# A change to a kernel

A Trainium2 kernel in raw Bass. Each change is traced through the code before it is run; then its result is given, and at the end why.

## The inputs

From the reference program:

~~~python
D_MODEL = 1024
BATCH = 1
SEQ = 1024
DEPTH = 2
DEC_BATCH = 8
DEC_SEQ = 4
PAST_LEN = 8192
PAGE_SIZE = 128
MIX_WIDTH = D_MODEL
MLA_DIM = MIX_WIDTH // 2
RWKV_DIM = MIX_WIDTH // 4
CONV_DIM = MIX_WIDTH - MLA_DIM - RWKV_DIM
MLA_HEADS = 8
MLA_V_DIM = MLA_DIM // MLA_HEADS
MLA_NOPE_DIM = 64
MLA_ROPE_DIM = 32
MLA_Q_RANK = 192
MLA_KV_RANK = 128
ROPE_THETA = 10000.0
ATTN_SCALE = (MLA_NOPE_DIM + MLA_ROPE_DIM) ** -0.5
Q_BLOCK = 128
RWKV_HEAD_DIM = 64
RWKV_HEADS = RWKV_DIM // RWKV_HEAD_DIM
DECAY_LORA = 64
ICLR_LORA = 64
GATE_LORA = 128
GN_EPS = 64e-5
CONV_WIDTH = 3
MLA_PROJ = MLA_Q_RANK + MLA_KV_RANK + MLA_ROPE_DIM
RWKV_PROJ = 3 * RWKV_DIM + DECAY_LORA + ICLR_LORA + GATE_LORA
CONV_PROJ = 3 * CONV_DIM
IN_COLS = MLA_PROJ + RWKV_PROJ + CONV_PROJ
N_GROUPS = 4
EXPERTS_PER_GROUP = 8
N_EXPERTS = N_GROUPS * EXPERTS_PER_GROUP
TOP_K = 2
EXPERT_FF = 256
MOE_BLOCK = 128
ALPHA = (2 * DEPTH) ** 0.25
BETA = (8 * DEPTH) ** -0.25
LN_EPS = 1e-5
RMS_EPS = 1e-6
~~~

The reference program's inputs, by name, type and shape:

~~~text
x_prompt: float32 [1, 1024, 1024]
x_sample: float32 [8, 4, 1024]
cache_ckv: float32 [2, 640, 128, 128]
cache_krope: float32 [2, 640, 128, 32]
state_wkv: float32 [2, 8, 4, 64, 64]
state_shift: float32 [2, 8, 1024]
state_conv: float32 [2, 8, 2, 256]
page_table: int32 [8, 64]
ln_in_g: float32 [1024]
ln_in_b: float32 [1024]
w_in: float32 [2, 1024, 2144]
g_qn: float32 [2, 192]
w_uq: float32 [2, 192, 8, 96]
g_kvn: float32 [2, 128]
w_uk: float32 [2, 128, 8, 64]
w_uv: float32 [2, 128, 8, 64]
mu_shift: float32 [2, 1024]
w0: float32 [2, 256]
w_decay: float32 [2, 64, 256]
a0: float32 [2, 256]
w_iclr: float32 [2, 64, 256]
w_gate_out: float32 [2, 128, 256]
k_k: float32 [2, 256]
k_a: float32 [2, 256]
r_k: float32 [2, 4, 64]
lnx_g: float32 [2, 256]
lnx_b: float32 [2, 256]
conv_w: float32 [2, 3, 256]
w_out: float32 [2, 1024, 1024]
ln1_g: float32 [2, 1024]
ln1_b: float32 [2, 1024]
w_group_router: float32 [2, 1024, 4]
b_group_router: float32 [2, 4]
w_expert_router: float32 [2, 1024, 32]
b_expert_router: float32 [2, 32]
w_exp_gate: float32 [2, 32, 1024, 256]
w_exp_up: float32 [2, 32, 1024, 256]
w_exp_down: float32 [2, 32, 256, 1024]
ln2_g: float32 [2, 1024]
ln2_b: float32 [2, 1024]
~~~

## The kernel

This version passes the check below. Parts that the changes do not touch are left out, as marked.

~~~python
from contextlib import ExitStack
import math
import numpy as np
import concourse.bass as bass
from concourse import mybir
F32 = mybir.dt.float32
I32 = mybir.dt.int32
ACT = mybir.ActivationFunctionType
ALU = mybir.AluOpType
AX = mybir.AxisListType
ds = bass.ds
L, D, P = 2, 1024, 128
SEQ, NB, NT = 1024, 8, 4
NPT = SEQ // P
TILES = NPT + 1
WS = NB * NT
TOK = SEQ + WS
# ... lines 18 to 20 left out
MLA = QR + KR + RR
RW, CV = 1024, 768
NF = (RW + CV) // P
COLS = MLA + RW + CV
RH = 4
SCALE = (64 + 32) ** -0.5
ALPHA = (2 * L) ** 0.25
NE, FF, BLK = 32, 256, 64
assert (2 * TOK - 2) // BLK <= NE
CAP = NE * P
# ... lines 31 to 37 stand in the diff
DECAY = -0.5 * float(np.exp(-0.5))
ROUNDS = 3
CH = P // 2
LEAD = 2
LAST1, LAST2 = 4, 6
OUT_ORDER = list(range(NPT - 1)) + [NPT, NPT - 1]
# ... lines 44 to 54 left out
C_OWN, C_TO_A = C_MH + 1, C_MH + 1 + NE
C_ROW = C_TO_A + NE
C_SEG = C_ROW + 1
C_SEG4 = C_SEG + 2 * P
C_QUAD = C_SEG4 + WS
C_END = C_QUAD + 1
NCB = -(-TOK // BLK)
Q_COL, Q_BLK, Q_FIRST = 0, P, P + NCB - 1
Q_TOK = Q_FIRST + NE
Q_END = Q_TOK + 2 * TILES
def routing_constants():
# ... lines 66 to 68 left out
    c[:, Q_FIRST:Q_FIRST + NE] = P * np.arange(NE)
    tok = np.arange(P)[:, None] + P * np.arange(TILES)[None]
    c[:, Q_TOK:Q_END] = np.tile(tok - NOROW, (1, 2))
# ... lines 72 to 75 left out
R_END = 868
def constants():
# ... lines 78 to 104 left out
    c[:, C_VALID:C_VALID + TILES] = tok < TOK
# ... lines 106 to 109 left out
    c[:, C_QUAD] = 4 * NOROW + i // 32
    c[:, C_ROW] = i
# ... lines 112 to 114 left out
def rope_tables():
# ... lines 116 to 119 left out
    t[:TOK, 0:16] = t[:TOK, 16:32] = np.cos(ang)
    t[:TOK, 32:48] = -np.sin(ang)
    t[:TOK, 48:64] = np.sin(ang)
# ... lines 123 to 126 left out
class Track:
    def __init__(self, sem):
        self.sem, self.count, self.made = sem, {}, 0
    def plan(self, stage, steps):
        for s in steps:
            assert (stage, s) not in self.count, (stage, s)
            self.count[stage, s] = len(self.count) + 1
    def at(self, stage, step):
        return self.count[stage, step]
    def mark(self, stage, step):
        self.made += 1
        assert self.count[stage, step] == self.made, (stage, step, self.count[stage, step], self.made)
        return 1
PE_PROJ = ("h0 h1 h2 h3 F0.0 F0.1 F0.2 F0.3 F0.4 h4 F0.5 F0.6 F0.7 F0.8 h5 F0.9 F0.10 F0.11 h6 F0.12 F0.13 h7 M0 M1 M2 M3 h8 "
           + " ".join(f"F1.{f}" for f in range(NF)) + " M4 M5 M6 M7 Ft M8 Fs").split()
ACT_PROJ = ("n0 n1 n2 h0 n3 h1 n4 h2 n5 h3 n6 h4 n7 F0.8 n8 h5 F0.9 F0.10 F0.11 h6 F0.12 F0.13 h7 M0 M1 M2 M3 h8 "
            + " ".join(f"F1.{f}" for f in range(8, NF)) + " M4 M5 M6 M7 Ft M8 Fs").split()
# ... lines 144 to 157 left out
DVE_S0 = ("2ssx 1sq1 1rr1 2sg 2kk 1sq2 1rr2 1off1 1off2 1off3 1wt 2rows 1vm 1u0 1um 2kkx 2logs 1y 1st0 1hnx 1conv 1z 1yn 2qn 2qr 2kk2 2rkv 2kn 2gramD 2gram23 2sq0 "
# ... lines 159 to 162 left out
DVE_SEAM = ("1off2 2sg 2ssx 2kk 1off3 1z 2rows 1wt 1u0 1st0 1conv 1u1 1st1 1y 2kkx 2logs 2qr 2kk2 2rkv").split()
# ... lines 164 to 166 left out
DVE_S1 = "sg ssx kk rows".split()
POOL_S1 = "rstd kkn".split()
def plan(T):
    heads, three = range(NH), range(3)
    T["dve"].plan("init", ["zero", "idx"])
    for l in range(L + 1):
# ... lines 173 to 240 left out
        for n in range(TILES):
# ... lines 242 to 248 left out
            T["dve"].plan(("out", l, n), ["h0"])
            if n == TILES - 1:
                T["dve"].plan(("route", l), ["E6"])
            T["dve"].plan(("out", l, n), ["h1", "v", "x"])
            T["pool"].plan(("out", l, n), ["rstd"])
# ... lines 254 to 260 stand in the diff
        for p in range(NE):
            T["pe"].plan(("moe", l), ([f"dn{p - 1}"] if p else []) + [f"hT{p}"] + ([f"gu{p + 1}"] if p + 1 < NE else []))
            T["act"].plan(("moe", l), ([f"dn{p - 1}"] if p else []) + [f"hT{p}"] + ([f"gu{p + 1}"] if p + 1 < NE else []))
            T["dve"].plan(("moe", l), ([f"yb{p - 1}"] if p else []) + ([f"hid{p + 1}"] if p + 1 < NE else []) + ([f"xT{p + 3}"] if p + 3 < NE else []))
        T["pe"].plan(("moe", l), [f"dn{NE - 1}"])
        T["act"].plan(("moe", l), [f"dn{NE - 1}"])
        T["dve"].plan(("moe", l), [f"yb{NE - 1}"])
def build(nc, a, o, scratch):
    with ExitStack() as ctx:
        def sem(name):
            return ctx.enter_context(nc.semaphore(name))
        T = {n: Track(sem(n + "_done")) for n in "pe act dve pool pe_a act_a dve_a pool_a pe_b act_b dve_b pe_s act_s dve_s".split()}
        plan(T)
        pe_m, act_m, dve_m, pool_m, pe_a, act_a, dve_a, pool_a, pe_b, act_b, dve_b, pe_s, act_s, dve_s = T.values()
        three, four = range(3), range(4)
        consts_in, zero_out = sem("consts_in"), sem("zero_out")
        x_in, y_out, ya_in = ([sem(f"{n}{u}") for u in three] for n in ("x_in", "y_out", "ya_in"))
        lnr_in, state_in, w_mix_in, window_in = (sem(n) for n in ("lnr_in", "state_in", "w_mix_in", "window_in"))
        w_in_s = [sem(f"w_in_s{j}") for j in range(5)]
        pd_out, pm_out = [sem(f"pd_out{u}") for u in four], [sem(f"pm_out{u}") for u in range(2)]
        xs_in, cv_in, row_in, rows_out, st_out = (sem(n) for n in ("xs_in", "cv_in", "row_in", "rows_out", "st_out"))
        mixA_out, mixS_out, mixC_out = sem("mixA_out"), sem("mixS_out"), sem("mixC_out")
        ckv_in, kr_in = [sem(f"ckv_in{u}") for u in four], [sem(f"kr_in{u}") for u in range(2)]
        rcst_in, w_out_s, ln1_in, mixT_in, hx_in, x_out = sem("rcst_in"), sem("w_out_s"), sem("ln1_in"), [sem(f"mixT_in{u}") for u in three], [sem(f"hx_in{u}") for u in three], sem("x_out")
        xb_in, yb_out = [sem("xb_in0"), sem("xb_in1")], sem("yb_out")
        guA_in, dnA_in = ([sem(f"{n}A_in{u}") for u in range(A_SLOTS)] for n in ("gu", "dn"))
        guB_in, dnB_in = ([sem(f"{n}B_in{u}") for u in range(B_SLOTS)] for n in ("gu", "dn"))
        def sb(name, shape, dt=F32, scope=ctx):
            return scope.enter_context(nc.sbuf_tensor(name, shape, dt))
        cst = sb("cst", [P, C_END])
        ident, ones = cst[:, C_ID:C_ID + P], cst[:, C_ONES:C_ONES + P]
        vec, vech, omu = sb("vec", [P, V_END]), sb("vech", [P, 6]), sb("omu", [P, 8])
        rows = sb("rows", [P, R_END])
        carry, xss, cvss, shp, cvs = sb("carry", [P, 16]), sb("xss", [P, 8, WS]), sb("cvss", [P, 6, WS]), sb("shp", [P, 8, WS]), sb("cvs", [P, 96])
        gates, m8, den, rden, negm = sb("gates", [P, 2, TILES]), sb("m8", [P, 8]), sb("den", [P, 8]), sb("rden", [P, 8]), sb("negm", [P, 8])
        gn, ss, bon = sb("gn", [P, 16]), sb("ss", [P, 4]), sb("bon", [P, 4])
        snmx, sneg, sden, sdn = sb("snmx", [32, 8]), sb("sneg", [P, 4]), sb("sden", [P, 8]), sb("sdn", [32, 8])
        smg, sdg, fade = sb("smg", [P, 5, 5]), sb("sdg", [P, 4]), sb("fade", [P, 4])
        pidx = sb("pidx", [P, 2, 32], I32)
# ... lines 300 to 306 stand in the diff
            lnr = sb("lnr", [P, 2 * D], scope=s)
            w_in = sb("w_in", [P, 8, COLS], scope=s)
            hTg, hTs = [sb(f"hT{g}", [P, 8, 512], scope=s) for g in range(2)], sb("hTs", [P, 8, WS], scope=s)
            stage, mst = [sb(f"stage{u}", [P, 512], scope=s) for u in range(5)], [sb(f"mst{u}", [P, MLA], scope=s) for u in range(2)]
        with ExitStack() as s:
# ... lines 312 to 333 left out
        with ExitStack() as s:
# ... lines 335 to 341 left out
            r_own, rcst = sb("r_own", [P, 2 * TILES, NE], scope=s), sb("rcst", [P, Q_END], scope=s)
# ... lines 343 to 345 left out
        with ExitStack() as s:
            xb = [sb(f"xb{k}", [P, D], scope=s) for k in range(2)]
            xbT, yb = [sb(f"xbT{k}", [P, D], scope=s) for k in range(2)], sb("yb", [P, D], scope=s)
            gt, hid, hidT = (sb(n, [P, 256], scope=s) for n in ("gt", "hid", "hidT"))
            w_slots = sb("w_slots", [P, (A_SLOTS + B_SLOTS) * SLOT], scope=s)
# ... lines 351 to 366 left out
        pquad = [PT[:].rearrange("p a k t -> p (a k t)")[:, 512 * k:512 * k + 512] for k in four]
# ... lines 368 to 381 left out
        def bc(t, shape):
            return t.unsqueeze(len(shape) - 1).to_broadcast(shape)
# ... lines 384 to 391 left out
        NF2 = 2 * NF
        y_dram = o["y"]
        xd, mixd, ybd, pd, pm = (scratch[n] for n in ("xd", "mixd", "ybd", "pd", "pm"))
        block = ctx.enter_context(nc.Block())
        @block.sync
        def _(sp):
            def load_layer(l):
                if l:
# ... lines 400 to 404 left out
                    sp.wait_ge(pe_m.sem, pe_m.at(("moe", l - 1), f"dn{NE - 1}"))
# ... lines 406 to 408 left out
            def load_state(l):
                for dst, src in ((vec[:], "vec"), (shp[:].rearrange("p f t -> p (f t)"), "shp"), (cvs[:], "cvs")):
                    sp.dma_start(dst, a[src][l]).then_inc(state_in, 16)
                sp.dma_start(rows[:], a["rows"][l:l + 1].to_broadcast([P, R_END])).then_inc(state_in, 16)
            def load_norm(l):
                if l:
                    sp.wait_ge(act_m.sem, act_m.at(("moe", l - 1), f"dn{NE - 1}"))
                    sp.wait_ge(dve_m.sem, dve_m.at(("moe", l - 1), f"yb{NE - 1}"))
                    sp.wait_ge(yb_out, 16 * NE * l)
                gb = ("ln_in", 0) if l == 0 else ("ln2", l - 1)
                sp.dma_start(lnr[:], a[gb[0]][gb[1]:gb[1] + 1].to_broadcast([P, 2 * D])).then_inc(lnr_in, 16)
            def load_w_in(l):
                if l:
                    sp.wait_ge(ya_in[2], 32 * (3 * (l - 1) + 1))
                src = a["w_in"][l].rearrange("p (k n) -> p k n", k=8)
                for j in four:
                    s = slice(MLA + 512 * j, min(MLA + 512 * j + 512, COLS))
                    sp.dma_start(w_in[:, :, s], src[:, :, s]).then_inc(w_in_s[j], 16)
                sp.dma_start(w_in[:, :, 0:MLA], src[:, :, 0:MLA]).then_inc(w_in_s[4], 16)
            def store_feature(l, g, f):
                n = g * NF + f
                evicted = dve_m if f < 8 else act_m
                sp.wait_ge(evicted.sem, evicted.at(("proj", l), f"F{g}.{f}"))
                sp.dma_start(pd[f * P:f * P + P, LEAD + 512 * g:LEAD + 512 * g + 512], stage[n % 4][:]).then_inc(pd_out[n % 4], 16)
            def store_rows_in(l, t):
                W = P if t < NPT else WS
                sp.wait_ge(act_m.sem, act_m.at(("proj", l), f"M{t}"))
                sp.dma_start(pm[t * P:t * P + W], mst[t % 2][:W]).then_inc(pm_out[t % 2], 16)
            def load_tile(l, i):
# ... lines 438 to 456 left out
                if i == 0:
                    for u in four:
# ... lines 459 to 464 left out
            def store_cache(l, i):
                W = WS if i == NPT else P
                sp.wait_ge(dve_a.sem, dve_a.at(("a", l, i), "rows"))
                row0 = l * TOK + i * P
# ... lines 469 to 511 left out
            def later_experts(l):
                for e in range(B_SLOTS, NE):
                    sp.wait_ge(pe_m.sem, pe_m.at(("moe", l), f"gu{e - B_SLOTS}"))
                    load_gu(l, e)
                    sp.wait_ge(pe_m.sem, pe_m.at(("moe", l), f"dn{e - B_SLOTS}"))
                    load_dn(l, e)
                    if e == 16 and l + 1 < L:
                        load_state(l + 1)
            sp.dma_start(cst[:], a["cst"]).then_inc(consts_in, 16)
            sp.dma_start(flat(pidx), a["pidx"]).then_inc(consts_in, 16)
            for l in range(L):
                if l == 0:
                    load_norm(0)
# ... lines 525 to 536 stand in the diff
                for f in range(NF):
                    store_feature(l, 1, f)
# ... lines 539 to 545 stand in the diff
                sp.dma_start(stS, a["stS"][l].rearrange("p (b f v) -> p b f v", b=NB, f=2)).then_inc(window_in, 16)
                for i in [NPT] + list(range(NPT)):
                    store_cache(l, i)
                    if i == NPT:
                        load_tile(l, 0)
                        load_conv(l, 0)
# ... lines 552 to 570 left out
                sp.dma_start(lnr1[:], a["ln1"][l:l + 1].to_broadcast([P, 2 * D])).then_inc(ln1_in, 16)
# ... lines 572 to 589 left out
                sp.dma_start(rcst[:], a["rcst"]).then_inc(rcst_in, 16)
# ... lines 591 to 601 left out
        def _(pool):
            def rsqrt(x, shape):
                mh = cst[:shape[0], C_MH:C_MH + 1]
                return pool.tensor_tensor(x, x, mh.to_broadcast(shape), ALU.pow)
            def ln_root(stage):
                pool.wait_ge(dve_m.sem, dve_m.at(stage, "v"))
                rsqrt(lnt[:, stage[2] % 2, 2:3], [P, 1]).then_inc(pool_m.sem, pool_m.mark(stage, "rstd"))
# ... lines 609 to 623 left out
            def pages(l, b, g):
                u = g
                pool.indirect_dma_start(flat(ckvr[u]), None, a["cache_ckv"],
                                        bass.IndirectOffsetOnAxis(ap=pidx[:, l, 4 * b + g:4 * b + g + 1], axis=0)).then_inc(ckv_in[u], 16)
            def ropes(l, b, g):
                pool.indirect_dma_start(krr[g % 2][:], None, a["cache_kr"],
                                        bass.IndirectOffsetOnAxis(ap=pidx[:, l, 4 * b + g:4 * b + g + 1], axis=0)).then_inc(kr_in[g % 2], 16)
# ... lines 631 to 649 left out
            def rows_in(l, p):
                if p >= 2:
                    pool.wait_ge(dve_m.sem, dve_m.at(("moe", l), f"xT{p - 2}"))
                for q in four:
                    pool.indirect_dma_start(xb[p % 2][:, 256 * q:256 * q + 256], None, x_quarters, bass.IndirectOffsetOnAxis(ap=idall[:, NE * q + p:NE * q + p + 1], axis=0),
                                            bounds_check=4 * TOK - 1, oob_is_err=False).then_inc(xb_in[p % 2], 16)
            def fetch(dst, src, row, p, in_):
                pool.indirect_dma_start(dst, None, src, bass.IndirectOffsetOnAxis(ap=row[:, p:p + 1], axis=0),
                                        bounds_check=SKIP - 1, oob_is_err=False).then_inc(in_, 16)
            w_gu, w_dn = (a[w].rearrange("e p n -> (e p) n") for w in ("w_gu", "w_dn"))
            def guA(l, p):
                if p >= A_SLOTS:
                    pool.wait_ge(pe_m.sem, pe_m.at(("moe", l), f"gu{p - A_SLOTS}"))
                fetch(wA[p % A_SLOTS][:, 0:4096], w_gu, rowA, p, guA_in[p % A_SLOTS])
            def dnA(l, p):
# ... lines 665 to 675 stand in the diff
                row_root(l, NPT)
                key_root(l, NPT)
                first_pages(l, 0)
                row_root(l, 0)
                key_root(l, 0)
# ... lines 681 to 690 left out
                pool.wait_ge(dve_m.sem, dve_m.at(("route", l), "ids"))
                pool.wait_ge(x_out, 16 * TILES * (l + 1))
                rows_in(l, 0)
                pool.wait_ge(dve_m.sem, dve_m.at(("route", l), "rows"))
                guA(l, 0)
                rows_in(l, 1)
                guA(l, 1)
                dnA(l, 0)
                for p in range(2, NE):
# ... lines 700 to 706 stand in the diff
                for t in range(TILES):
                    ln_root(("norm", l + 1, t))
                    if t + 3 < TILES:
                        gather(l + 1, t + 3)
        @block.tensor
        def _(pe):
            def tr(out, in_, w=P):
                s = w if isinstance(w, slice) else slice(0, w)
# ... lines 715 to 717 left out
            def transposed_rows(l, t):
                W = P if t < NPT else WS
                pe.wait_ge(dve_m.sem, dve_m.at(("norm", l, t), "x"))
                if t >= 2:
                    pe.wait_ge(act_m.sem, act_m.at(("proj", l), f"h{t - 2}"))
                elif l:
                    pe.wait_ge(act_m.sem, act_m.at(("moe", l - 1), f"dn{NE - 1}"))
# ... lines 725 to 728 left out
            def feature(l, g, f):
                n = g * NF + f
                if n >= 2:
                    g2, f2 = divmod(n - 2, NF)
                    evicted = dve_m if f2 < 8 else act_m
                    pe.wait_ge(evicted.sem, evicted.at(("proj", l), f"F{g2}.{f2}"))
                if f == 0:
                    pe.wait_ge(act_m.sem, act_m.at(("proj", l), f"h{4 * g + 3}"))
# ... lines 737 to 741 left out
            def latent_rows(l, t):
                if t >= 2:
                    pe.wait_ge(act_m.sem, act_m.at(("proj", l), f"M{t - 2}"))
                elif l:
                    pe.wait_ge(dve_m.sem, dve_m.at(("moe", l - 1), f"yb{NE - 1}"))
# ... lines 747 to 753 left out
            def sample_features(l):
                pe.wait_ge(act_m.sem, act_m.at(("proj", l), "h8"))
                pe.wait_ge(act_m.sem, act_m.at(("proj", l), f"F1.{NF - 2}"))
                for k in range(8):
                    for j in four:
                        n = min(512, (NF - 4 * j) * P)
                        m = mm(bank[4][32 * j:32 * j + 32, 0:n], hTs[:, k, :], w_in[:, k, MLA + 512 * j:MLA + 512 * j + n], k == 0, k == 7)
                m.then_inc(pe_m.sem, pe_m.mark(("proj", l), "Ft"))
            def sample_features_T(l):
                pe.wait_ge(act_m.sem, act_m.at(("proj", l), "Ft"))
                for f in range(NF):
                    j = f // 4
                    s = slice(32 * j, 32 * j + 32)
                    m = tr(bank[j][:, f % 4 * WS:f % 4 * WS + WS], stage[4][s, f % 4 * P:f % 4 * P + P], s)
                m.then_inc(pe_m.sem, pe_m.mark(("proj", l), "Fs"))
            def project(l):
                for t in four:
# ... lines 771 to 780 left out
                for f in range(12, NF):
                    feature(l, 0, f)
                transposed_rows(l, 7)
                for t in four:
                    latent_rows(l, t)
                transposed_rows(l, 8)
                for f in range(NF):
# ... lines 788 to 793 left out
            class Tile:
                def __init__(self, l, i):
# ... lines 796 to 799 left out
                    self.chunks = [slice(0, WS)] if self.sample else [slice(0, CH), slice(CH, P)]
# ... lines 801 to 830 left out
                def mlaT(self):
                    W = self.W
                    out = Q[0] if self.seam else K[0]
                    pe.wait_ge(dve_a.sem, dve_a.at(self.k, "rows"))
# ... lines 835 to 843 left out
                def kks(self):
# ... lines 845 to 850 left out
                    for f in range(2):
                        m = mm(K[2][:W, 256 + 2 * f:258 + 2 * f], t1[:, f, :W], cst[:, C_HSEL:C_HSEL + 2], True, True)
# ... lines 853 to 861 left out
                def kkb(self):
                    W = self.W
                    pe.wait_ge(pool_a.sem, pool_a.at(self.k, "kkn"))
                    for h in range(RH):
                        f, s = h // 2, 64 * (h % 2)
                        m = mm(K[2][s:s + 64, 256 + f * P:256 + f * P + W], gn[:W, h:h + 1].to_broadcast([W, 64]), ident[:W, :W], True, True)
# ... lines 868 to 1298 left out
            class Output:
# ... lines 1300 to 1323 left out
                def turned(self, n):
                    l = self.l
                    pe.wait_ge(dve_m.sem, dve_m.at(("out", l, n), "x"))
                    if n:
                        pe.wait_ge(act_m.sem, act_m.at(("out", l, n - 1), "lg"))
# ... lines 1329 to 1333 left out
                def logits(self, n):
                    l = self.l
                    pe.wait_ge(act_m.sem, act_m.at(("out", l, n), "xT"))
# ... lines 1337 to 1341 left out
            def last_slot(l, w, t):
# ... lines 1343 to 1380 left out
                pe.wait_ge(dve_m.sem, dve_m.at(("route", l), "E6"))
# ... lines 1382 to 1385 left out
                pe.wait_ge(dve_m.sem, dve_m.at(("route", l), "E7"))
# ... lines 1387 to 1390 left out
                pe.wait_ge(dve_m.sem, dve_m.at(("route", l), "E8"))
                mm(rank[:, 7 * NE:8 * NE], cst[:, C_LT:C_LT + P], chosen[:, 7 * NE:8 * NE], False, True)
                mm(Q[1][:, 64:64 + NE], ones, chosen[:, 7 * NE:8 * NE], False, True).then_inc(pe_m.sem, pe_m.mark(("route", l), "rank"))
                for c in range(2 * TILES):
                    g = 32 * (c % 4)
                    if c in (0, 8):
                        pe.wait_ge(dve_m.sem, dve_m.at(("route", l), f"oh{c // 8}"))
                    m = mm(Q[2][g:g + 32, 0:P], r_own[:, c, :], r_col[:, c, :], c < 4, c >= 2 * TILES - 4)
                m.then_inc(pe_m.sem, pe_m.mark(("route", l), "part"))
                pe.wait_ge(dve_m.sem, dve_m.at(("route", l), "part"))
                for q in four:
                    m = mm(Q[3][:, 32 * q:32 * q + 32], r_part[:, P * q:P * q + P], cst[:, C_SEL4:C_SEL4 + 32], True, True)
                m.then_inc(pe_m.sem, pe_m.mark(("route", l), "ids"))
            def experts(l):
# ... lines 1405 to 1421 left out
                def dn(p, at):
                    pe.wait_ge(act_m.sem, act_m.at(k, f"hT{p}"))
                    if p:
                        pe.wait_ge(act_m.sem, act_m.at(k, f"dn{p - 1}"))
                        pe.wait_ge(dve_m.sem, dve_m.at(k, f"yb{p - 1}"))
# ... lines 1427 to 1433 left out
                    m.then_inc(pe_m.sem, pe_m.mark(k, f"dn{p}"))
                pe.wait_ge(dve_m.sem, dve_m.at(("route", l), "rows"))
# ... lines 1436 to 1456 left out
        def _(act):
# ... lines 1458 to 1464 left out
            def scaled(l, t):
                act.wait_ge(x_in[t % 3], 16 * (l * 3 + t // 3 + 1))
                act.activation(c_x[t % 3][:], c_x[t % 3][:], ACT.Copy, scale=ALPHA).then_inc(act_m.sem, act_m.mark(("norm", l, t), "ax"))
# ... lines 1468 to 1472 left out
            def transposed_rows(l, t):
# ... lines 1474 to 1479 left out
                m.then_inc(act_m.sem, act_m.mark(("proj", l), f"h{t}"))
            def conv_feature(l, g, f):
# ... lines 1482 to 1484 left out
                cp(stage[n % 4][:], bank[4 + n % 2]).then_inc(act_m.sem, act_m.mark(("proj", l), f"F{g}.{f}"))
            def latent_rows(l, t):
# ... lines 1487 to 1489 left out
                cp(mst[t % 2][:W], bank[6 + t % 2][:W, 0:MLA]).then_inc(act_m.sem, act_m.mark(("proj", l), f"M{t}"))
            def sample_features(l):
                act.wait_ge(pe_m.sem, pe_m.at(("proj", l), "Ft"))
                act.wait_ge(zero_out, 48)
# ... lines 1494 to 1496 left out
                m.then_inc(act_m.sem, act_m.mark(("proj", l), "Ft"))
            def sample_features_T(l):
# ... lines 1499 to 1504 left out
                cp(cvss[:, 4:6], v3(bank[3], 2, WS)).then_inc(act_m.sem, act_m.mark(("proj", l), "Fs"))
# ... lines 1506 to 1689 left out
                    act.wait_ge(pe_b.sem, pe_b.at(self.k, "R"))
# ... lines 1691 to 1823 left out
            class Output:
                def __init__(self, l):
                    self.l, self.at = l, 0
                def turned(self, n):
# ... lines 1828 to 1831 left out
                    cp(o_xT[:], K23).then_inc(act_m.sem, act_m.mark(("out", l, n), "xT"))
                def logits(self, n):
                    l, i = self.l, OUT_ORDER[n]
                    act.wait_ge(pe_m.sem, pe_m.at(("lg", l, n), "lg"))
                    cp(lg[:, i, :], K[2][:, 0:36]).then_inc(act_m.sem, act_m.mark(("out", l, n), "lg"))
# ... lines 1837 to 1865 left out
            def output(l):
                k = ("route", l)
                act.wait_ge(dve_m.sem, dve_m.at(k, "E8"))
                act.activation(r_g[:, 0:36], r_g[:, 0:36], ACT.Exp).then_inc(act_m.sem, act_m.mark(k, "e1"))
                act.activation(r_g[:, 72:81], r_g[:, 72:81], ACT.Exp).then_inc(act_m.sem, act_m.mark(k, "e2"))
            def experts(l):
                k = ("moe", l)
                def gu(p):
                    act.wait_ge(pe_m.sem, pe_m.at(k, f"gu{p}"))
                    act.activation(gt[:], pB[:, 0:256], ACT.Tanh, scale=0.5).then_inc(act_m.sem, act_m.mark(k, f"gu{p}"))
                def hT(p):
                    act.wait_ge(pe_m.sem, pe_m.at(k, f"hT{p}"))
                    cp(hidT[:], pC[:, 0:256]).then_inc(act_m.sem, act_m.mark(k, f"hT{p}"))
                def dn(p):
# ... lines 1880 to 1900 stand in the diff
                load_x(0, t)
            for l in range(L):
                project(l)
                sample_tile(l)
                first_slot(l)
# ... lines 1906 to 1917 left out
        def _(dve):
            def tt(out, x, y, op):
                return dve.tensor_tensor(out, x, y, op)
            def variance(stage, x):
                u = stage[2] % 2
# ... lines 1923 to 1927 left out
                dve.tensor_scalar(lnt[:, u, 2:3], lnt[:, u, 1:2], 1e-5, None, ALU.add).then_inc(dve_m.sem, dve_m.mark(stage, "v"))
            def normalized(stage, x, out, g):
                u = stage[2] % 2
                dve.wait_ge(pool_m.sem, pool_m.at(stage, "rstd"))
                dve.scalar_tensor_tensor(out[:], x[:], lnt[:, u, 0:1], g[:, 0:D], ALU.subtract, ALU.mult)
                dve.drain()
                dve.scalar_tensor_tensor(out[:], out[:], lnt[:, u, 2:3], g[:, D:2 * D], ALU.mult, ALU.add)\
                    .then_inc(dve_m.sem, dve_m.mark(stage, "x"))
# ... lines 1936 to 1943 left out
            def norm_v(l, t):
# ... lines 1945 to 1947 left out
                else:
                    dve.wait_ge(ya_in[u], 32 * (3 * (l - 1) + t // 3 + 1))
                    dve.wait_ge(act_m.sem, act_m.at(("norm", l, t), "ax"))
# ... lines 1951 to 1960 left out
            def shift_feature(l, g, f):
                n = g * NF + f
                src, dst = bank[4 + n % 2], stage[n % 4]
# ... lines 1964 to 1972 left out
            def sample_features(l):
                dve.wait_ge(act_m.sem, act_m.at(("proj", l), "Fs"))
# ... lines 1975 to 1986 left out
            def project(l):
                for t in four:
# ... lines 1989 to 2010 left out
            class Tile:
# ... lines 2012 to 2036 left out
                def rows(self):
# ... lines 2038 to 2044 left out
                    dve.scalar_tensor_tensor(rowt[:W, 0:QR], rowt[:W, 0:QR], ss[:W, 2:3], rows[:W, R_GQ:R_GQ + QR], ALU.mult, ALU.mult)
                    self.done(dve.scalar_tensor_tensor(rowt[:W, QR:QR + KR], rowt[:W, QR:QR + KR], ss[:W, 3:4], rows[:W, R_GKV:R_GKV + KR],
                                                       ALU.mult, ALU.mult), "rows")
# ... lines 2048 to 2063 left out
                def logs_summed(self):
                    W = self.W
                    dve.drain()
                    if self.sample:
                        for f in range(2):
                            dve.tensor_tensor_scan(l1[:, f, :W], cst[:, C_SEG4:C_SEG4 + WS], lw[:, f, :W], 0.0, ALU.mult, ALU.add)
                    else:
                        dve.tensor_tensor_scan(flat(l1), cst[:, C_SEG:C_SEG + 2 * P], flat(lw), 0.0, ALU.mult, ALU.add)
# ... lines 2072 to 2078 left out
                def qr(self):
                    W = self.W
                    q3, x3, t3 = (v[:W].rearrange("p (h r) -> p h r", h=NH) for v in (qr, K[0][:, 0:256], tmpr))
                    def trig(c, w):
                        return cs[:W, c:c + w].unsqueeze(1).to_broadcast([W, NH, w])
# ... lines 2084 to 2329 left out
                    dve.wait_ge(act_b.sem, act_b.at(self.k, "R"))
# ... lines 2331 to 2384 left out
            class Nothing:
# ... lines 2386 to 2391 left out
                def rows(self):
# ... lines 2393 to 2529 left out
            def choose(l, m, n, step=None):
                i = OUT_ORDER[m]
                w = n - m
                tiles = slice(i, i + w)
# ... lines 2534 to 2539 left out
                rev = cst[:, C_REV:C_REV + NE]
                def first(out, vals, top, count):
                    tt(out, vals, bc(top, [P, w, count]), ALU.is_equal)
                    dve.drain()
                    tt(out, out, rev[:, 0:count].unsqueeze(1).to_broadcast([P, w, count]), ALU.mult)
# ... lines 2545 to 2549 left out
                dve.wait_ge(act_m.sem, act_m.at(("out", l, n - 1), "lg"))
                tt(x, x, rows[:, R_BR:R_BR + 36].unsqueeze(1).to_broadcast([P, w, 36]), ALU.add)
# ... lines 2552 to 2570 left out
                if i == NPT:
                    valid = cst[:, C_VALID + i:C_VALID + i + 1]
# ... lines 2573 to 2581 left out
                if step:
                    done.then_inc(dve_m.sem, dve_m.mark(("route", l), step))
            class Output:
                def __init__(self, l):
                    self.l, self.at = l, 0
                def residual(self, n, q):
# ... lines 2588 to 2591 left out
                    s = slice(512 * q, 512 * q + 512)
# ... lines 2593 to 2615 left out
            def last_slot(l, w, t):
# ... lines 2617 to 2624 left out
                def spread(x):
                    return x.unsqueeze(1).to_broadcast([8, 4, 32])
# ... lines 2627 to 2640 left out
                done(tt(selw[:], cst[:, C_SEL4:C_SEL4 + 32].unsqueeze(1).to_broadcast([P, NB, 32]), bc(K[3][:, 256:264], [P, NB, 32]), ALU.mult), "sel")
# ... lines 2642 to 2654 left out
            def route(l):
                k_ = ("route", l)
                total = Q[1][:, 64:64 + NE]
                choose(l, 7, 8, "E7")
                choose(l, 8, 9, "E8")
# ... lines 2660 to 2663 left out
                before, spot = (r_t[11][:, NE * k:NE * k + NE] for k in range(2))
                k_of, n64, base, late, col, page, left = (r_pos[:, 2 * TILES * k:2 * TILES * k + 2 * TILES] for k in range(7))
                spots = r_e[:].rearrange("p k (i e) -> p (k i) e", e=NE)
                wide, blocks = [P, 2 * TILES, NE], rcst[:, Q_BLK:Q_BLK + NCB - 1]
                def by_expert(x):
                    return x.unsqueeze(1).to_broadcast(wide)
                dve.wait_ge(pe_m.sem, pe_m.at(k_, "rank"))
                tt(r_k[:].rearrange("p (k i) e -> p k i e", k=2), r_e[:].rearrange("p k (i e) -> p k i e", e=NE),
                   Q[0][:, 0:TILES * NE].rearrange("p (i e) -> p i e", i=TILES).unsqueeze(1).to_broadcast([P, 2, TILES, NE]), ALU.mult)
                tt(r_cnt[:, :, 0:NCB - 2], bc(total, [P, NE, NCB - 2]), blocks[:, 1:].unsqueeze(1).to_broadcast([P, NE, NCB - 2]), ALU.is_gt)
# ... lines 2674 to 2676 left out
                dve.tensor_scalar(free, total, float(BLK), None, ALU.is_le)
                dve.drain()
                tt(r_n64[:], bc(k_of, [P, 2 * TILES, NCB - 1]), blocks.unsqueeze(1).to_broadcast([P, 2 * TILES, NCB - 1]), ALU.is_ge)
# ... lines 2680 to 2684 left out
                tt(spot, nth, free, ALU.mult)
                dve.drain()
                tt(r_k[:], spots, by_expert(before), ALU.mult)
                dve.tensor_scalar(spot, spot, 1.0, None, ALU.add)
                dve.tensor_scalar(late, n64, 2.0, None, ALU.is_ge)
                dve.scalar_tensor_tensor(col, n64, -float(BLK), k_of, ALU.mult, ALU.add)
                dve.tensor_scalar(page, n64, 0.0, float(BLK), ALU.is_equal, ALU.mult)
# ... lines 2692 to 2701 left out
                tt(r_k[:], by_expert(spot), bc(base, wide), ALU.is_equal)
                dve.drain()
                tt(spots, spots, r_k[:], ALU.add)
                dve.drain()
                tt(r_own[:], spots, bc(rcst[:, Q_TOK:Q_END], wide), ALU.mult)
# ... lines 2707 to 2712 stand in the diff
                dve.wait_ge(act_m.sem, act_m.at(k_, "e2"))
                dve.tensor_reduce(s0, g4, AX.X, ALU.add)
                dve.tensor_scalar(s1, s4, 1.0, None, ALU.add)
                dve.drain()
                tt(s0, s0, s1, ALU.mult)
# ... lines 2718 to 2720 left out
                tt(gates[:, 0, :], s2, cst[:, C_VALID:C_VALID + TILES], ALU.mult)
                dve.drain()
                tt(gates[:, 1, :], gates[:, 0, :], s4, ALU.mult)
                dve.wait_ge(pe_m.sem, pe_m.at(k_, "part"))
                dve.tensor_copy(r_part[:].rearrange("p (q r t) -> p q r t", q=4, r=4), Q[2][:, 0:P].rearrange("p (q t) -> p q t", q=4).unsqueeze(2).to_broadcast([P, 4, 4, 32])).then_inc(dve_m.sem, dve_m.mark(k_, "part"))
                tt(r_k[:], spots, by_expert(rcst[:, Q_FIRST:Q_FIRST + NE]), ALU.mult)
# ... lines 2727 to 2730 left out
                dve.wait_ge(pe_m.sem, pe_m.at(k_, "ids"))
                dve.tensor_scalar(idall[:], Q[3][:, 0:4 * NE], 4.0, cst[:, C_QUAD:C_QUAD + 1], ALU.mult, ALU.add).then_inc(dve_m.sem, dve_m.mark(k_, "ids"))
                dve.tensor_reduce(page, r_k[:], AX.X, ALU.add)
                tt(has, has, free, ALU.mult)
                dve.scalar_tensor_tensor(who, who, float(P), erow[:].to_broadcast([P, NE]), ALU.mult, ALU.add)
                dve.drain()
                tt(dga[:], page, col, ALU.add)
                tt(nth, has, cst[:, C_TO_A:C_TO_A + NE], ALU.mult)
                dve.tensor_scalar(has, has, -float(SKIP), float(SKIP), ALU.mult, ALU.add)
                dve.tensor_scalar(erow[:], erow[:], float(NE * P), None, ALU.add)
# ... lines 2741 to 2746 stand in the diff
                    dve.wait_ge(act_m.sem, act_m.at(k, f"gu{p}"))
                    dve.scalar_tensor_tensor(gt[:], gt[:], 1.0, pB[:, 0:256], ALU.add, ALU.mult)
                    dve.drain()
                    dve.scalar_tensor_tensor(hid[:], gt[:], 0.5, pB[:, 256:512], ALU.mult, ALU.mult).then_inc(dve_m.sem, dve_m.mark(k, step))
                def rows_of(p):
                    dve.wait_ge(pe_m.sem, pe_m.at(k, f"dn{p}"))
                    dve.wait_ge(yb_out, 16 * (l * NE + p))
                    dve.tensor_copy(yb[:, 0:512], pD[:, 0:512]).then_inc(dve_m.sem, dve_m.mark(k, f"yb{p}"))
# ... lines 2755 to 2771 left out
            dve.memset(stage[4][:], 0.0).then_inc(dve_m.sem, dve_m.mark("init", "zero"))
# ... lines 2773 to 2775 left out
            dve.tensor_copy(erow[:], cst[:, C_ROW:C_ROW + 1])
            dve.drain()
            dve.tensor_scalar(flat_idx, flat_idx, cst[:, C_PMOD:C_PMOD + 1], None, ALU.add).then_inc(dve_m.sem, dve_m.mark("init", "idx"))
            for l in range(L):
# ... lines 2780 to 2785 left out
                route(l)
# ... lines 2787 to 2791 left out
def layout(I):
# ... lines 2793 to 2795 left out
    x[:SEQ], x[SEQ:TOK] = g["x_prompt"][0], g["x_sample"].reshape(WS, D)
# ... lines 2797 to 2819 left out
    A["rows"] = np.concatenate([g[n].reshape(L, -1) for n in ("g_qn", "g_kvn", "lnx_g", "lnx_b", "b_group_router", "b_expert_router")], -1)
# ... lines 2821 to 2835 left out
    pages = np.repeat(g["page_table"].reshape(NB * 4, 16), 8, axis=1).T
    A["pidx"] = np.concatenate([pages + l * POOL for l in range(L)], 1)
    A["rcst"] = routing_constants()
    A["cst"], A["window"], A["cs"] = constants(), causal_window(), rope_tables()
    return {k: np.ascontiguousarray(v) for k, v in A.items()}
OUTS = {"y": (TILES * P, D), "ckv": (L * TOK, KR), "kr": (L * TOK, RR), "wkv_p": (L, P, 128), "sh_p": (L, P, 8), "cv_p": (L, P, 2, 2),
        "sh_s": (L, P, 256), "wkv_s": (L, P, 1024), "cv_s": (L, P, 96)}
def kernel(**inputs):
# ... lines 2844 to 2849 left out
    scratch = {n: nc.dram_tensor(n, s, t).ap() for n, s, t in
               (("xd", (TILES * P, D), F32), ("mixd", (TILES, P, D), F32), ("ybd", (CAP, D), F32),
                ("pd", (NF * P, LEAD + SEQ), F32), ("pm", (TILES * P, MLA), F32))}
    build(nc, a, o, scratch)
    r = run(nc, [{"in_" + n: v for n, v in arrays.items()}], core_ids=[0]).results[0]
    R = {n: np.asarray(r["out_" + n]) for n in OUTS}
    y = R["y"]
    ckv, kr = R["ckv"].reshape(L, TOK, KR), R["kr"].reshape(L, TOK, RR)
# ... lines 2858 to 2867 left out
    out = (y[:SEQ].reshape(1, SEQ, D), y[SEQ:TOK].reshape(NB, NT, D),
# ... lines 2869 to 2871 left out
~~~

## The check

Each version is built for the chip and then run in the instruction-level simulator with its race detector on. The run must end, and the outputs must be finite and agree with the reference within bounds. A version can fail by a data race, a semaphore race, a deadlock, NaN or inf, wrong values, a read of memory that it has not written, or a refusal by the build. The simulator fills memory that was never written with NaN and refuses most reads of bytes that still belong to an earlier tile.

## Change 1, to the kernel above

~~~diff
--- before.py
+++ after.py
@@ -31,7 +31,7 @@
 SLOT, A_PLACES, B_PLACES = 6144, (2, 3), (4, 5, 6, 0, 1)
 A_SLOTS, B_SLOTS = len(A_PLACES), len(B_PLACES)
 SKIP = L * NE * P
-NOROW = 2048
+NOROW = 4096
 BIG = 1e30
 LOW = -3e38
 KP = 16
@@ -254,7 +254,7 @@
         T["pe"].plan(("lg", l, NPT), ["xT", "lg"])
         T["pe"].plan(("route", l), ["rank", "part", "ids"])
         T["act"].plan(("route", l), ["e1", "e2"])
-        T["dve"].plan(("route", l), ["E7", "E8", "oh0", "oh1", "part", "ids", "rows"])
+        T["dve"].plan(("route", l), ["E7", "E8", "oh0", "oh1", "part", "ids", "rows", "out"])
         T["pe"].plan(("moe", l), ["gu0"])
         T["act"].plan(("moe", l), ["gu0"])
         T["dve"].plan(("moe", l), ["xT0", "xT1", "hid0", "xT2"])
@@ -300,7 +300,7 @@
         dga = sb("dga", [P, 2 * TILES], I32)
         idall = sb("idall", [P, 4 * NE], I32)
         rowA, offA = sb("rowA", [P, NE], I32), sb("offA", [1, NE], I32)
-        erow = sb("erow", [P, 1])
+        erow, yrow = sb("erow", [P, 1]), sb("yrow", [P, NE], I32)
         bns, lnt = sb("bns", [P, 2, 12]), sb("lnt", [P, 2, 4])
         with ExitStack() as s:
             c_a, c_b, c_x, c_h = ([sb(f"c_{n}{u}", [P, D], scope=s) for u in three] for n in "abxh")
@@ -525,12 +525,16 @@
                     load_state(0)
                     load_w_in(0)
                     load_layer(0)
+                if l == 0:
+                    sp.wait_ge(dve_m.sem, dve_m.at("init", "zero"))
                 for f in range(NF):
                     store_feature(l, 0, f)
+                    if l == 0:
+                        for n in range(NE * f // NF, NE * (f + 1) // NF):
+                            sp.dma_start(ybd[n * P:n * P + P].rearrange("p (h c) -> p h c", h=2), stage[4][:].unsqueeze(1).to_broadcast([P, 2, 512])).then_inc(zero_out, 16)
                 for t in four:
                     store_rows_in(l, t)
                 if l == 0:
-                    sp.wait_ge(dve_m.sem, dve_m.at("init", "zero"))
                     for q in range(2):
                         sp.dma_start(mixd[NPT][:, 512 * q:512 * q + 512], stage[4][:]).then_inc(zero_out, 16)
                     sp.dma_start(pd.rearrange("(f p) t -> p f t", p=P)[:, :, 0:LEAD], stage[4][:, 0:NF * LEAD].rearrange("p (f t) -> p f t", f=NF)).then_inc(zero_out, 16)
@@ -539,7 +543,7 @@
                 for t in range(4, TILES):
                     store_rows_in(l, t)
                 if l == 0:
-                    sp.wait_ge(zero_out, 48)
+                    sp.wait_ge(zero_out, 48 + 16 * NE)
                 load_tile(l, NPT)
                 sp.dma_start(wukT, a["wukT"][l]).then_inc(window_in, 16)
                 sp.dma_start(window[:], a["window"]).then_inc(window_in, 16)
@@ -665,11 +669,17 @@
                 if p >= A_SLOTS:
                     pool.wait_ge(pe_m.sem, pe_m.at(("moe", l), f"dn{p - A_SLOTS}"))
                 fetch(wA[p % A_SLOTS][:, 4096:SLOT], w_dn, rowA, p, dnA_in[p % A_SLOTS])
+            def rows_out_of(l, p):
+                pool.wait_ge(dve_m.sem, dve_m.at(("moe", l), f"yb{p}"))
+                pool.wait_ge(act_m.sem, act_m.at(("moe", l), f"dn{p}"))
+                pool.indirect_dma_start(ybd[:], bass.IndirectOffsetOnAxis(ap=yrow[:, p:p + 1], axis=0), yb[:], None,
+                                        bounds_check=CAP - 1, oob_is_err=False).then_inc(yb_out, 16)
             def gather(l, t):
                 if t >= 3:
                     pool.wait_ge(dve_m.sem, dve_m.at(("norm", l, t - 3), "v"))
+                W = P if t < NPT else WS
                 for k, c in enumerate((c_a, c_b)):
-                    pool.indirect_dma_start(c[t % 3][:], None, ybd[:], bass.IndirectOffsetOnAxis(ap=dga[:, TILES * k + t:TILES * k + t + 1], axis=0)).then_inc(ya_in[t % 3], 16)
+                    pool.indirect_dma_start(c[t % 3][:W], None, ybd[:], bass.IndirectOffsetOnAxis(ap=dga[:W, TILES * k + t:TILES * k + t + 1], axis=0)).then_inc(ya_in[t % 3], 16)
             for t in range(TILES):
                 ln_root(("norm", 0, t))
             for l in range(L):
@@ -700,7 +710,13 @@
                     rows_in(l, p)
                     guA(l, p)
                     dnA(l, p - 1)
+                    if p == 3:
+                        pool.wait_ge(dve_m.sem, dve_m.at(("route", l), "out"))
+                    if p >= 3:
+                        rows_out_of(l, p - 3)
                 dnA(l, NE - 1)
+                for p in range(NE - 3, NE):
+                    rows_out_of(l, p)
                 pool.wait_ge(yb_out, 16 * NE * (l + 1))
                 for t in three:
                     gather(l + 1, t)
@@ -1880,21 +1896,14 @@
                     act.wait_ge(pe_m.sem, pe_m.at(k, f"dn{p}"))
                     act.wait_ge(yb_out, 16 * (l * NE + p))
                     cp(yb[:, 512:1024], pD[:, 512:1024]).then_inc(act_m.sem, act_m.mark(k, f"dn{p}"))
-                def store(p):
-                    act.wait_ge(dve_m.sem, dve_m.at(k, f"yb{p}"))
-                    act.wait_ge(act_m.sem, act_m.at(k, f"dn{p}"))
-                    act.dma_start(ybd[p * P:p * P + P], yb[:]).then_inc(yb_out, 16)
                 gu(0)
                 for p in range(NE):
                     if p:
                         dn(p - 1)
                     hT(p)
-                    if p:
-                        store(p - 1)
                     if p + 1 < NE:
                         gu(p + 1)
                 dn(NE - 1)
-                store(NE - 1)
                 for t in three:
                     load_x(l + 1, t)
             for t in three:
@@ -2707,6 +2716,7 @@
                 for k, (c, e) in enumerate(((0, 8), (8, 2 * TILES))):
                     tt(r_col[:, c:e, :], bc(col[:, c:e], [P, e - c, P]), rcst[:, Q_COL:Q_COL + P].unsqueeze(1).to_broadcast([P, e - c, P]), ALU.is_equal)\
                         .then_inc(dve_m.sem, dve_m.mark(k_, f"oh{k}"))
+                dve.tensor_scalar(yrow[:], rcst[:, Q_FIRST:Q_FIRST + NE], cst[:, C_ROW:C_ROW + 1], None, ALU.add)
                 tt(r_who[:], till.unsqueeze(1).to_broadcast([P, NE, NE]), bc(nth, [P, NE, NE]), ALU.is_lt)
                 g4 = r_g[:, 0:36].rearrange("p (i g) -> p i g", g=4)
                 s0, s1, s2, s3, s4 = (r_g[:, 36 + 9 * k:45 + 9 * k] for k in range(5))
@@ -2741,6 +2751,10 @@
                 dve.drain()
                 tt(offA[:], nth[0:1], cst[0:1, C_OWN:C_OWN + NE], ALU.add)
                 tt(rowA[:], who, has, ALU.add).then_inc(dve_m.sem, dve_m.mark(k_, "rows"))
+                for q in four:
+                    r = slice(32 * q, 32 * q + 32)
+                    m = dve.scalar_tensor_tensor(yrow[r], idall[r, NE * q:NE * q + NE], -4.0 * TOK, yrow[r], ALU.add, ALU.max)
+                m.then_inc(dve_m.sem, dve_m.mark(k_, "out"))
             def experts(l):
                 k = ("moe", l)
                 def hidden(p, step):
~~~

### Trace

1. Hunks in order.
 - `NOROW` goes from 2048 to 4096, which feeds `C_QUAD` and `Q_TOK`.
 - The plan gains a DVE mark `"out"` after `"rows"`.
 - A persistent `yrow` [P, 32] int32 is added, 128 B per partition.
 - SP zero-fills `ybd` from `stage[4]` with 32 DMAs on `zero_out`, and its `"init","zero"` wait moves earlier.
 - SP's wait on `zero_out` becomes `48 + 16 * NE`.
 - Pool gains `rows_out_of`, a scatter of `yb` into `ybd` through `yrow`. `gather` is cut to `W` partitions.
 - Pool's expert loop issues the scatters.
 - ACT loses `store`.
 - DVE's `route` writes `yrow` twice.

2. `NOROW`. A filled place sums to tok - 4096, and `idall` = 4·(tok - 4096) + 16384 + i//32 = 4·tok + i//32. An empty place gives 16384 + i//32, above the bound 4·1056 - 1 = 4223, so `rows_in` still skips it. The integers are exact in fp32. Closed.

3. `yrow` values. Does `idall[r, NE*q : NE*q+NE]` describe the right places? `r_part` repeats the 32 slots of group q over four partition groups, so `idall[32r+t, 32q+e]` holds slot 32q+t of expert e. Taking partition group q with column group q gives slot 32q+t on partition 32q+t, the row of `yb`. Filled: the largest value is 4·1055 + 3 - 4224 = -1, so the max keeps 128·e + i. Empty: at least 16384 - 4224 = 12160, above `CAP - 1` = 4095, so the row is skipped. The old 2048 would have given 3968, which explains the first hunk. Closed.

4. DVE legality and order. Each quarter op has both SBUF inputs starting at partition 32q, the same quadrant. The first `yrow` write reads `rcst` and `cst`, both already in use in `route`. Drains lie between that write, the `idall` write and the quarter ops (the one before `tt(dga[:], page, col, ALU.add)` is one). The mark sits on the fourth op, and the Trainium skill describes VectorE as strict FIFO. Plan order `..., "ids", "rows", "out"` agrees with code order. Closed.

5. Space. The growth is 128 B per partition. The full total cannot be formed because `V_END` and columns that `C_END` builds on lie in left-out lines. No finding.

6. Pool order, tested as a deadlock. At p = 3: `rows_in(3)` needs `xT1`; `guA(3)` needs `gu1`; `dnA(2)` needs PE `dn0`; then `"out"`, and scatter 0 needs `yb0` and ACT `dn0`. DVE reaches `yb0` after `hid0`, `xT2`, `hid1` and `xT3`, since the plan puts `yb{p-1}` first in trip p = 1. At a middle p, scatter p-3 needs `yb{p-3}`, which follows `xT{p}` on DVE. `rows_in(p)` is issued earlier in the same pool trip. `yb{p-3}` needs scatters 0..p-4, all issued by trip p-1. `dnA(p-1)` needs PE `dn{p-3}`, which needs `yb{p-4}` and so scatters 0..p-5. At the end, `dnA(31)` needs `dn29`, which needs `yb28`, which needs scatters 0..27; trip 31 has issued scatter 28. Scatters 29, 30 and 31 then chain. No cycle.

7. `yb` and `yb_out`. Scatter p waits for both halves of `yb`, and both writers wait for `16 * (l * NE + p)`. One scatter is in flight at a time, so this count stays unambiguous. The last wait is `16 * NE * (l + 1)` before the gathers. Closed.

8. Waits that left with `store`. ACT used to wait on `yb{p-1}` before `gu(p+1)`, which overwrites `gt`. Does DVE's `hid{p}` still finish reading `gt` first? PE transposes `hid` for `hT{p}` before it marks `gu{p+1}`, and ACT waits on that mark. The PE wait on `hid{p}` is in a left-out line, but the data dependency requires one, and the change touches none of it. `hidT` and the `yb` halves keep their own waits. No fault shown.

9. `gather` with W = 32 for tile 8. Slot 8 % 3 = 2 was fully gathered for tiles 2 and 5, so partitions 32..127 hold earlier finite data, not unwritten bytes. Those rows are beyond `TOK` and are not returned. The semaphore still gains 32 per tile. Closed.

10. Zero fill, counted. `NE * (f + 1) // NF` over f = 0..13 covers n = 0..31 once. Each source is `stage[4][:].unsqueeze(1).to_broadcast([P, 2, 512])`; a repeated source is legal. `zero_out` receives 32 + 2 + 1 = 35 increments of 16, or 560 in all. SP waits `48 + 16 * NE` = 560, the exact total, before `load_tile(l, NPT)`. That side closes, and it also puts the fills before the later scatters.

11. Is there another waiter on `zero_out`? ACT's `sample_features` contains `act.wait_ge(pe_m.sem, pe_m.at(("proj", l), "Ft"))` and then `act.wait_ge(zero_out, 48)`. The diff leaves it at 48. Before the change there were exactly three DMAs, so 48 meant all had finished. Now 35 DMAs share the semaphore, and any three completions reach 48. The first fills are issued in the feature loop, well ahead of the `mixd` and `pd` writes that the 48 used to count.

12. What that wait guards. PE's `sample_features_T` waits for ACT's `Ft` and transposes out of `stage[4]`, so `stage[4]` is refilled under that mark. All 32 fills and the three old DMAs read `stage[4]` as the zero source. With 48 reached by any three, up to 32 other DMAs may still be reading while ACT overwrites the buffer. A late reader would put projection values where zeros belong.

13. Could something else order all 35 before ACT's `Ft`? ACT's order is `M7 Ft M8 Fs`. SP's 560 wait comes after `store_rows_in(l, 8)`, which needs `M8`, hence after `Ft`. The feature stores use `pd_out[n % 4]`, and their completion says nothing about the fills. The Trainium skill's DMA page states that completion is not FIFO per issuing engine, and that with two DMAs in flight on one semaphore a threshold can be passed by the later one's early increments. Being issued earlier on SP closes nothing. Layer 1 repeats the wait with the semaphore long at 560, so the fault is in layer 0.

14. Weighing. Routing indices, slot order, the scatter chain and the narrowed gather hold. The stale `act.wait_ge(zero_out, 48)` does not: different increments can meet it, on every schedule. It is reached in layer 0's projection, before any expert runs. The overwrite of `stage[4]` under reading DMAs is its consequence and comes one instruction later, so a semaphore race is the expected first report, with a data race on `stage[4]` as the close alternative.

Verdict before the run: it fails with a semaphore race (chance of passing: 5 in 100).

### Result

The version passed the check. It also gave the right result on a Trainium2 chip.

## Why change 1 passed

A near version failed with a data race:

~~~text
RaceCondition: Single-core race (core 0)
WRITE(w_slots) without proper synchronization with prior op WRITE(r_t11) which is DVE instruction #1818, but this WRITE is only synchronized with DVE instructions through #1817. The current op is SDMA packets on SWDGE queue 0 (qPoolDynamic) engines 0,1,2,3,4,5,6,7,8,9,10,11,12,13,14,15 (#68 on engine 0).
[cut]
~~~

From that version to this one (the hunks that bear on the fault; 3 others are left out):

~~~diff
--- before.py
+++ after.py
@@ -2713,4 +2717,5 @@
                     tt(r_col[:, c:e, :], bc(col[:, c:e], [P, e - c, P]), rcst[:, Q_COL:Q_COL + P].unsqueeze(1).to_broadcast([P, e - c, P]), ALU.is_equal)\
                         .then_inc(dve_m.sem, dve_m.mark(k_, f"oh{k}"))
+                dve.tensor_scalar(yrow[:], rcst[:, Q_FIRST:Q_FIRST + NE], cst[:, C_ROW:C_ROW + 1], None, ALU.add)
                 tt(r_who[:], till.unsqueeze(1).to_broadcast([P, NE, NE]), bc(nth, [P, NE, NE]), ALU.is_lt)
                 g4 = r_g[:, 0:36].rearrange("p (i g) -> p i g", g=4)
@@ -2749,7 +2754,6 @@
                 for q in four:
                     r = slice(32 * q, 32 * q + 32)
-                    dve.tensor_scalar(spot[r], idall[r, NE * q:NE * q + NE], float(4 * TOK), float(CAP), ALU.is_ge, ALU.mult)
-                dve.drain()
-                dve.scalar_tensor_tensor(yrow[:], rcst[:, Q_FIRST:Q_FIRST + NE], cst[:, C_ROW:C_ROW + 1], spot, ALU.add, ALU.add).then_inc(dve_m.sem, dve_m.mark(k_, "out"))
+                    m = dve.scalar_tensor_tensor(yrow[r], idall[r, NE * q:NE * q + NE], -4.0 * TOK, yrow[r], ALU.add, ALU.max)
+                m.then_inc(dve_m.sem, dve_m.mark(k_, "out"))
             def experts(l):
                 k = ("moe", l)
~~~

The easiest place to break was the tail of `route`, after the mark `"rows"`. Pool waits for that mark and then runs `guA(l, 0)`, whose `fetch` writes `w_slots`. The message shows that this write needs an order after a DVE write to `r_t11`. The two are likely sharing bytes, being tensors of different scopes.

The near version wrote `spot[r]` after `"rows"`, and `spot` comes from `r_t[11]`. Pool's wait covers DVE only through that mark. The message says the same: WRITE(r_t11) is DVE instruction #1818, while the `w_slots` write is synchronized through #1817. Likely #1817 is the `"rows"` op and #1818 a `spot[r]` write.

Here, after `"rows"`, only `dve.scalar_tensor_tensor(yrow[r], idall[r, ...], -4.0 * TOK, yrow[r], ALU.add, ALU.max)` remains. It touches `yrow` and `idall`, both allocated outside the scopes. The read of the scoped `rcst` moved ahead of `"rows"`, into the first `yrow` write. The `"out"` wait before the first scatter then orders `yrow` itself.

The deciding rule, from the code and the message: a semaphore wait covers the producer only up to the marked instruction.

The trace in hindsight. Step 13 went wrong: it said completion of the `pd_out` stores "says nothing about the fills". What `act.wait_ge(zero_out, 48)` protects is reads of `stage[4]`, as step 12 found. The Trainium skill's DMA page says that, within one queue of one SDMA engine, when a later descriptor completes an earlier one has finished reading, though not writing. All 35 zero DMAs are issued on SP before the group 1 feature stores, and both kinds span 128 partitions, so 16 engines. Reuse of `stage[n % 4]` needs the completion of such a store before ACT reaches `Ft`. That wait is likely in the lines left out, but `n % 4` and the ACT order are printed. The zero writes are covered by SP's wait for 560. With that order, three more claims do not hold: step 12's "up to 32 other DMAs may still be reading", step 13's "Being issued earlier on SP closes nothing", and step 14's overwrite of `stage[4]` under reading DMAs.

So 48 is loose as a count of 35 DMAs, but not what orders the reads; step 14's certainty "on every schedule" was unfounded. Why the checker raised no semaphore race is not shown.

Step 4 never asked which memory the DVE ops after `"rows"` touch, the near version's fault.

To carry over. When work is added after a mark that releases scoped scratch to a DMA, check that every later operand is allocated outside that scope. When a shared semaphore's threshold goes stale, separate the reads from the writes it guarded: later completions on the same queue and the same engines can order the earlier reads.
